# A change to a kernel

A Trainium2 kernel in Tile. Each change is traced through the code before it is run; then its result is given, and at the end why.

## The inputs

From the reference program:

~~~python
D_MODEL = 1024
BATCH = 1
SEQ = 256
DEPTH = 2
GRID_W = 64
CTX_LEN = 256
HEAD_DIM = 64
N_FREQ = HEAD_DIM // 4
ROPE_BASE = 10000.0
Q_BLOCK = 128
BRANCH_WIDTH = D_MODEL // 2
N_BRANCHES = 3
A_Q_HEADS = BRANCH_WIDTH // HEAD_DIM
A_KV_HEADS = 2
A_GROUP = A_Q_HEADS // A_KV_HEADS
B_DV = 128
B_HEADS = BRANCH_WIDTH // B_DV
B_DK = 64
GLA_RANK = 16
GLA_TAU = 16.0
GLA_CHUNK = 64
C_HEADS = BRANCH_WIDTH // (2 * HEAD_DIM)
FFN_DIM = 2816
CONV_WIDTH = 3
ADA_CHUNKS = 6
EPS = 1e-6
PROJ_SIZES = (
    A_Q_HEADS * HEAD_DIM, A_KV_HEADS * HEAD_DIM, A_KV_HEADS * HEAD_DIM,
    B_HEADS * B_DK, B_HEADS * B_DK, B_HEADS * B_DV, B_HEADS * B_DV,
    2 * GLA_RANK,
    C_HEADS * 2 * HEAD_DIM, C_HEADS * 2 * HEAD_DIM, C_HEADS * 2 * HEAD_DIM,
    N_BRANCHES * D_MODEL,
)
PROJ_TOTAL = sum(PROJ_SIZES)
SPLIT_POINTS = tuple(int(v) for v in np.cumsum(PROJ_SIZES)[:-1])
kernel_name = 'hybrid_gated_parallel_mixer_dit_block'
_drawn_inputs = setup_inputs
def setup_inputs(seed: int = 0) -> dict:
    key = jax.random.key(seed)
    ks = jax.random.split(key, 20)
    nrm = jax.random.normal
    f = jnp.float32
    return {
        'x': nrm(ks[0], (BATCH, SEQ, D_MODEL), f),
        'c': nrm(ks[1], (BATCH, D_MODEL), f),
        'ctx': nrm(ks[2], (BATCH, CTX_LEN, D_MODEL), f),
        'c_ctx': nrm(ks[3], (D_MODEL,), f),
        'ada_w': nrm(ks[4], (DEPTH, D_MODEL, ADA_CHUNKS * D_MODEL), f) * (0.5 * D_MODEL ** -0.5),
        'ada_b': 0.02 * nrm(ks[5], (DEPTH, ADA_CHUNKS * D_MODEL), f),
        'norm_g': 1.0 + 0.05 * nrm(ks[6], (DEPTH, 4, D_MODEL), f),
        'w_in': nrm(ks[7], (DEPTH, D_MODEL, PROJ_TOTAL), f) * D_MODEL ** -0.5,
        'qk_norm_a': 1.0 + 0.05 * nrm(ks[8], (DEPTH, 2, HEAD_DIM), f),
        'gla_w_decay': nrm(ks[9], (DEPTH, 2, GLA_RANK, B_HEADS * B_DK), f) * GLA_RANK ** -0.5,
        'gla_b_decay': 0.1 * nrm(ks[10], (DEPTH, 2, B_HEADS * B_DK), f),
        'gla_norm': 1.0 + 0.05 * nrm(ks[11], (DEPTH, B_DV), f),
        'diff_lambda': 0.1 * nrm(ks[12], (DEPTH, 4, HEAD_DIM), f),
        'diff_norm': 1.0 + 0.05 * nrm(ks[13], (DEPTH, 2 * HEAD_DIM), f),
        'w_branch': nrm(ks[14], (DEPTH, N_BRANCHES, BRANCH_WIDTH, D_MODEL), f) * BRANCH_WIDTH ** -0.5,
        'w_out': nrm(ks[15], (DEPTH, D_MODEL, D_MODEL), f) * D_MODEL ** -0.5,
        'w_ffn_in': nrm(ks[16], (DEPTH, D_MODEL, 2 * FFN_DIM), f) * D_MODEL ** -0.5,
        'ffn_conv_w': nrm(ks[17], (DEPTH, CONV_WIDTH, FFN_DIM), f) * CONV_WIDTH ** -0.5,
        'ffn_conv_b': 0.02 * nrm(ks[18], (DEPTH, FFN_DIM), f),
        'w_ffn_out': nrm(ks[19], (DEPTH, FFN_DIM, D_MODEL), f) * FFN_DIM ** -0.5,
    }
def setup_inputs(seed=0):
    import zlib
    import numpy as np
    out = dict(_drawn_inputs(seed))
    spreads = {}
    factors = {'qk_norm_a': 8.0,
     'gla_b_decay': 4.379,
     'gla_norm': 3.958,
     'diff_lambda': 4.279,
     'diff_norm': 3.148,
     'ffn_conv_b': 7.532}
    for name, (base, spread) in spreads.items():
        noise = np.random.default_rng([zlib.crc32(name.encode()), seed]).standard_normal(out[name].shape)
        drawn = base * np.exp(spread * noise) if base else spread * noise
        out[name] = __import__('jax').numpy.asarray(drawn.astype(out[name].dtype))
    for name, factor in factors.items():
        out[name] = (out[name] * factor).astype(out[name].dtype)
    return out
~~~

## The kernel

This version passes the check below. Parts that the changes do not touch are left out, as marked.

~~~python
# ... lines 1 to 7 stand in the diff
from concourse import mybir
F32 = mybir.dt.float32
F32R = mybir.dt.float32r
I32 = mybir.dt.int32
AF = mybir.ActivationFunctionType
ALU = mybir.AluOpType
AX = mybir.AxisListType
P = 128
D = 1024
KD = D // P
SEQ = 256
CTX = 256
T = SEQ + CTX
DEPTH = 2
HD = 64
GRID_W = 64
N_FREQ = 16
ROPE_BASE = 10000.0
FFN = 2816
# ... lines 27 to 41 stand in the diff
    plan = []
# ... lines 43 to 49 stand in the diff
        for kind, n in (("qb", 2), ("kb", 2), ("ka", 1), ("qa", 4), ("kc", 4), ("qc", 4), ("gb", 4)):
            for m in range(n):
                if l or (kind, m) not in SLICED:
                    plan.append(((l, kind, m), KD * P))
        for d in range(KD):
            for n in (1, 0, 2):
                plan.append(((l, "gt", n, d), KD * P))
                plan.append(((l, "br", n, d), 4 * P))
        for half in range(2):
            for k in range(0, KD, 2):
                plan.append(((l, "wo", half, k), D))
        for j in range(NF):
            plan.append(((l, "fg", j), KD * P))
            plan.append(((l, "fv", j), KD * P))
        for half in range(2):
            for k in range(0, NF, 2):
                plan.append(((l, "fo", half, k), D))
    return plan
def weight_offsets():
    off, at = {}, 0
    for key, n in weight_plan():
        off[key] = (at, n)
        at += P * n
    return off, at
def stationary(w):
    k, c = w.shape
    return w.reshape(k // P, P, c).transpose(1, 0, 2).reshape(P, -1)
def pack_weights(w_in, w_branch, w_out, w_ffn_in, w_ffn_out):
    off, total = weight_offsets()
    flat = np.empty(total, np.float32)
    for key, (at, n) in off.items():
        l, kind = key[:2]
        wi = w_in[l]
# ... lines 83 to 89 stand in the diff
            a = wi[:, c0:c0 + P]
        elif kind == "br":
            a = w_branch[l, key[2]][:, key[3] * P:(key[3] + 1) * P]
        elif kind == "s":
            a = np.concatenate([wi[key[2] * P:(key[2] + 1) * P, OFF[x] + m * P:OFF[x] + (m + 1) * P] for x, m in SLICED], 1)
        elif kind == "fg":
            a = w_ffn_in[l][:, key[2] * P:(key[2] + 1) * P]
        elif kind == "fv":
            a = w_ffn_in[l][:, FFN + key[2] * P:FFN + (key[2] + 1) * P]
        elif kind in ("wo", "fo"):
            a = (w_out if kind == "wo" else w_ffn_out)[l][key[3] * P:(key[3] + 2) * P, key[2] * 512:(key[2] + 1) * 512]
        else:
            c0 = OFF[kind] + key[2] * P
            a = wi[:, c0:c0 + P]
        flat[at:at + P * n] = stationary(a).reshape(-1)
    return flat
def shape_constants():
    c = np.zeros((P, C_N), np.float32)
    t = np.arange(P)
# ... lines 109 to 111 left out
    c[:, C_ID:C_ID + P] = np.eye(P)
# ... lines 113 to 116 left out
    pos = np.arange(SEQ)
    row, col = (pos // GRID_W).astype(np.float32), (pos % GRID_W).astype(np.float32)
    inv = (np.float32(ROPE_BASE) ** (-np.arange(N_FREQ, dtype=np.float32) / np.float32(N_FREQ))).astype(np.float32)
    for p in range(P):
        d = p % HD
        ang = ((row if d < 32 else col) * inv[d % 16]).astype(np.float32)
        c[p, C_COS:C_COS + SEQ] = np.cos(ang)
        c[p, C_SIN:C_SIN + SEQ] = np.sin(ang) * (-1.0 if d % 32 < 16 else 1.0)
    c[:HD, C_HO] = 1.0
    c[HD:, C_HO + 1] = 1.0
    m = np.stack([same & le, same & ge], 1).astype(np.int32)
    return c, m.reshape(P, 2 * P)
def pack_small(l, norm_g, ada_b, conv_w, conv_b, qk_g, gla_g, lam, diff_g):
    v = np.empty((P, L_N), np.float32)
    v[:, L_G:L_G + 32] = norm_g[l].reshape(4 * KD, P).T
    v[:, L_AB:L_AB + 48] = ada_b[l].reshape(48, P).T
    v[:, L_CW:L_CW + 66] = conv_w[l].reshape(3 * NF, P).T
    v[:, L_CB:L_CB + 22] = conv_b[l].reshape(NF, P).T
    v[:, L_GQ] = np.tile(qk_g[l, 0], 2)
    v[:, L_GK] = np.tile(qk_g[l, 1], 2)
    v[:, L_GLA] = gla_g[l]
    v[:, L_DIF] = diff_g[l]
    v[:, L_LAM:L_LAM + 256] = lam[l].reshape(1, 256)
    return v
def pack_decay(l, w, b):
    a = np.zeros((33, 4, 2, HD), np.float32)
    for s in range(2):
        a[16 * s:16 * s + 16, :, s, :] = w[l, s].reshape(16, 4, HD)
        a[32, :, s, :] = b[l, s].reshape(4, HD)
# ... lines 146 to 154 stand in the diff
        self.cp = pool("const", bufs=1)
        self.sm = pool("small", bufs=6)
        self.wp = pool("weights", bufs=3)
        self.ap = pool("act", bufs=1)
        self.psp = pool("psp", bufs=8 - MM_BANKS, space=bass.MemoryType.PSUM)
        self.mmp = pool("mmp", bufs=MM_BANKS, space=bass.MemoryType.PSUM)
        self.n = 0
        cp = self.cp
        self.ccs = cp.tile([P, KD, 2], F32, name="ccs")
        nc.sync.dma_start(self.ccs, cc)
        self.ident = cp.tile([P, P], F32, name="ident")
        nc.sync.dma_start(self.ident, consts[:, C_ID:C_ID + P])
        self.S = [cp.tile([P, L_LAM], F32, name=f"S{l}") for l in range(DEPTH)]
        nc.sync.dma_start(self.S[0], small[0, :, :L_LAM])
        self.C = cp.tile([P, C_TRI - C_COS], F32, name="C")
        self.mhalf = cp.tile([P, 16], F32, name="mhalf")
        nc.vector.memset(self.mhalf, -0.5)
# ... lines 172 to 177 stand in the diff
        self.ggla = [cp.tile([P, 1], F32, name=f"ggla{l}") for l in range(DEPTH)]
        self.scol = cp.tile([P, KD, 32], F32, name="scol")
        nc.vector.memset(self.scol, 0.0)
        e = self.sm.tile([P, KD, 2], F32, tag="cc", name="cce")
        nc.scalar.activation(e, self.ccs, AF.Exp, scale=-1.0)
        e2 = self.sm.tile([P, KD, 2], F32, tag="cc", name="cce2")
        nc.vector.tensor_scalar_add(e2, e, 1.0)
# ... lines 185 to 190 stand in the diff
        for l in range(DEPTH):
            self.lambdas(l)
    def nm(self, s):
        self.n += 1
        return f"{s}_{self.n}"
    def raw(self, n):
        return self.wp.tile([P, WCH], F32, tag="raw", name=self.nm("raw"), bufs=5)[:, :n]
    def ps(self):
        return self.psp.tile([P, 512], F32, tag="ps", name=self.nm("ps"))
    def mm(self):
        return self.mmp.tile([P, 512], F32, tag="mm", name=self.nm("mm"))
    def st(self, n=4):
        return self.sm.tile([P, 8], F32, tag="st", name=self.nm("st"), bufs=24)[:, :n]
    def lambdas(self, l):
        nc = self.nc
        lp = self.raw(256)
        nc.sync.dma_start(lp, self.d["small"][l, :, L_LAM:])
        lp = lp.rearrange("p (a d) -> p a d", a=4)
        pr = self.sm.tile([P, 2, HD], F32, tag="lamp", name=self.nm("lamp"), bufs=1)
        for i in range(2):
            nc.vector.tensor_mul(pr[:, i, :], lp[:, 2 * i, :], lp[:, 2 * i + 1, :])
        s = self.st(2)
        nc.vector.reduce_sum(s, pr, axis=AX.X)
        e = self.st(2)
        nc.scalar.activation(e, s, AF.Exp)
        init = 0.8 - 0.6 * math.exp(-0.3 * l)
        nc.vector.scalar_tensor_tensor(self.lam[l], e[:, 0:1], init, e[:, 1:2], ALU.add, ALU.subtract)
        nc.vector.tensor_scalar_mul(self.ggla[l], self.S[l][:, L_GLA:L_GLA + 1], 0.5)
        nc.vector.tensor_scalar_mul(self.gdif[l], self.S[l][:, L_DIF:L_DIF + 1], 1.0 - init)
    def ada_unit(self, l, cols, raw=None):
        nc = self.nc
        bank = self.ps()
        acc = bank[:, :P]
        nj = sum(n for _, n in cols) // P
        kb = 8 // nj
        for k2 in range(0, KD, kb):
            r = (raw or self.raw)(1024).rearrange("p (k c) -> p k c", k=kb)
            at = 0
            for c0, n in cols:
                nc.sync.dma_start(r[:, :, at:at + n], self.d["ada"][l, k2 * P:(k2 + kb) * P, c0:c0 + n].rearrange("(k p) c -> p k c", p=P))
                at += n
            for k in range(kb):
                for j in range(nj):
                    nc.tensor.matmul(acc[32 * j:32 * j + 32, :], self.scol[:, k2 + k, :], r[:, k, j * P:(j + 1) * P],
                                     start=k2 + k == 0, stop=k2 + k == KD - 1, skip_group_check=True)
            yield 460
        rows = self.sm.tile([P, P], F32, tag="arow", name=self.nm("arow"), bufs=2)
        nc.vector.tensor_copy(rows[:32 * nj], acc[:32 * nj])
        tp = bank[:, P:P + 32 * nj]
        nc.tensor.transpose(tp, rows[:32 * nj], self.ident[:32 * nj, :32 * nj])
        self.ada_end(l, cols, tp.rearrange("p (j r) -> p j r", j=nj)[:, :, 0:2])
    def ada_end(self, l, cols, src):
        nc = self.nc
        j = 0
        for c0, n in cols:
            b, w = c0 // P, n // P
# ... lines 247 to 291 stand in the diff
        raw = self.raw(n)
        nc.sync.dma_start(raw, self.d["wflat"][at:at + P * n].rearrange("(p f) -> p f", p=P))
        with self.tc.high_priority() if urgent else nullcontext():
            h = self.wp.tile([P, WCH], F32R, tag="wh", name=self.nm("wh"))[:, :n]
            nc.scalar.copy(h, raw)
            lo = self.wp.tile([P, WCH], F32R, tag="wl", name=self.nm("wl"))[:, :n]
            nc.vector.tensor_sub(lo, raw, h.bitcast(F32))
        return h, lo
    def split(self, h, lo, x):
        self.nc.scalar.copy(h, x)
        self.nc.vector.tensor_sub(lo, x, h.bitcast(F32))
    def proj(self, ps, w, xh, xl, nk, first=True, last=True):
# ... lines 304 to 309 left out
    def proj_steps(self, ps, w, xh, xl, nk):
        n = ps.shape[1]
        for k in range(nk):
            self.proj(ps, [a[:, k * P:(k + 1) * P] for a in w], lambda i: xh(k), lambda i: xl(k), 1, k == 0, k == nk - 1)
            yield 1.25 * n
    def rstd(self, ms, n):
        r = self.st(n)
        self.nc.gpsimd.tensor_tensor(r, ms, self.mhalf[:, :n], ALU.pow)
        return r
    def square_sums(self, junk, x, out):
        self.nc.scalar.activation(junk, x, AF.Square, scale=D ** -0.5, accum_out=out)
# ... lines 321 to 330 left out
        ps = self.ps().rearrange("p (i c) -> p i c", i=2)
# ... lines 332 to 352 left out
        for half in range(2):
# ... lines 354 to 360 left out
        self.square_sums(tp.tile([P, 512], F32, tag="junk", name=self.nm("junk"), bufs=1), y, s[:, i:i + 1])
# ... lines 362 to 366 left out
    def outputs(self, key, nk, x, tp, gains, order, fill=iter(())):
        y, part = {}, {}
        def half(i, gs):
# ... lines 370 to 398 left out
        self.nc.tensor.matmul(ps, xh, wh, start=first, stop=False)
        self.nc.tensor.matmul(ps, xh, wl, start=False, stop=False)
        self.nc.tensor.matmul(ps, xl, wh, start=False, stop=last)
# ... lines 402 to 433 left out
    def transposed(self, wk, p, nkeys, eng):
# ... lines 435 to 439 left out
        if eng:
            nc.scalar.copy(pt, tp[:, :nkeys])
# ... lines 442 to 444 left out
    def headnorm(self, wk, o, rs):
        nc = self.nc
        nq = o.shape[1]
        on = wk.tile([P, nq, P], F32, tag="on", name=self.nm("on"), bufs=1)
        nc.vector.tensor_tensor(on, o, rs.unsqueeze(2).to_broadcast([P, nq, P]), ALU.mult)
        sq = wk.tile([P, nq, P], F32, tag="osq", name=self.nm("osq"), bufs=1)
        nc.scalar.activation(sq, on, AF.Square)
        ss = self.st(nq)
        nc.vector.reduce_sum(ss, sq, axis=AX.X)
        ms = self.st(nq)
        nc.gpsimd.tensor_scalar(ms, ss, 1.0 / P, EPS, ALU.mult, ALU.add)
        r = self.rstd(ms, nq)
        nc.vector.tensor_tensor(on, on, r.unsqueeze(2).to_broadcast([P, nq, P]), ALU.mult)
        return on
    def headnorm_out(self, on, yh, yl, gain):
        nc = self.nc
        nq = on.shape[1]
        tp = self.ps()[:, :nq * P]
        for q in range(nq):
            nc.tensor.transpose(tp[:, q * P:(q + 1) * P], on[:, q, :], self.ident)
        nc.scalar.activation(yh, tp, AF.Copy, scale=gain)
        nc.vector.scalar_tensor_tensor(yl, tp, gain, yh.bitcast(F32), ALU.mult, ALU.subtract)
    def vproj(self, l, u, V, blocks, tiles=range(4)):
        nc = self.nc
# ... lines 469 to 484 stand in the diff
        ps = self.mm()[:, :c1 - c0]
        self.proj(ps, self.weights(key), lambda k: uh[:, k, c0:c1], lambda k: ul[:, k, c0:c1], KD)
        return ps
    def uproj_steps(self, key, u, c0, c1):
        uh, ul = u
        ps = self.mm()[:, :c1 - c0]
        yield from self.proj_steps(ps, self.weights(key), lambda k: uh[:, k, c0:c1], lambda k: ul[:, k, c0:c1], KD)
        return ps
    def head_scale(self, wk, ps, n):
        nc = self.nc
        nt = n // P
        sq = wk.tile([P, T], F32, tag="sq", name=self.nm("sq"), bufs=1)[:, :n]
        nc.scalar.activation(sq, ps, AF.Square)
        bank = self.ps()
        for t in range(nt):
            nc.tensor.matmul(bank[32 * t:32 * t + 32, :P], self.C[:, C_HO - C_COS:C_HO - C_COS + 32], sq[:, t * P:(t + 1) * P], start=True, stop=True, skip_group_check=True)
        rows = self.sm.tile([P, P], F32, tag="arow", name=self.nm("rows"), bufs=2)
        nc.vector.tensor_copy(rows[:32 * nt], bank[:32 * nt, :P])
        st = bank[:, P:P + 32 * nt]
        nc.tensor.transpose(st, rows[:32 * nt], self.ident[:32 * nt, :32 * nt])
        ms = self.st(2 * nt)
        nc.vector.tensor_scalar(ms.rearrange("p (t e) -> p t e", e=2), st.rearrange("p (t r) -> p t r", r=32)[:, :, 0:2], 1.0 / HD, EPS, ALU.mult, ALU.add)
        return self.rstd(ms, 2 * nt)
    def softmax_unit(self, wk, s, nk, bias, scale, acc):
        p = wk.tile([P, 512], F32, tag="p", name=self.nm("p"), bufs=4)[:, :nk]
        self.nc.scalar.activation(p, s, AF.Exp, bias=bias, scale=scale, accum_out=acc)
# ... lines 511 to 518 left out
    def attention_a(self, l, wk, u, V, yA, q0, nq):
# ... lines 520 to 522 left out
        ps = self.uproj((l, "ka", 0), u, 0, T)
        rk = self.head_scale(wk, ps, T)
        kx = wk.tile([P, T], F32, tag="x", name=self.nm("kx"), bufs=2)
        nc.scalar.activation(kx, ps, AF.Copy, scale=self.S[l][:, L_GK:L_GK + 1])
# ... lines 527 to 547 left out
        def end(m, o, sums):
            rs = self.st(2 * nqt)
            nc.vector.reciprocal(rs, sums)
            bc = self.broadcast(rs, nqt)
            y = wk.tile([P, T], F32, tag="on", name=self.nm("on"), bufs=1)[:, :nq]
            nc.scalar.copy(y, bc)
            nc.vector.tensor_mul(y, y, o)
            self.split(yA[0][:, m, :], yA[1][:, m, :], y)
# ... lines 556 to 582 left out
    def attention_c(self, l, wk, u, V, yC, q0, nq):
# ... lines 584 to 602 left out
        def end(m, on):
            self.headnorm_out(on, yC[0][:, m, :], yC[1][:, m, :], self.gdif[l])
# ... lines 605 to 656 left out
    def gla_decay(self, l, ek, V):
        nc = self.nc
        t0 = ek.tile([P, 512], F32, tag="ee", name=self.nm("t0"), bufs=2)
        nc.gpsimd.dma_start(t0, self.d["consts"][:, C_TRI:])
        tri = ek.tile([P, 512], F32R, tag="tri", name=self.nm("tri"))
        nc.vector.tensor_copy(tri, t0)
        raw = ek.tile([P, 512], F32, tag="ee", name=self.nm("w2"), bufs=2)[:98]
        nc.gpsimd.dma_start(raw, self.d["decay"][l])
        w2 = ek.tile([P, 512], F32R, tag="ee", name=self.nm("w2"), bufs=2)[:98]
        nc.scalar.copy(w2, raw)
        nc.vector.tensor_sub(w2[64:97], raw[64:97], w2[64:97].bitcast(F32))
        rT = ek.tile([P, T], F32R, tag="ee", name=self.nm("rT"), bufs=2)[:98]
        nc.vector.tensor_copy(rT[96:98], self.ones[96:98, 0:1].to_broadcast([2, T]))
        tp = self.ps()[:32, :]
        for t in range(4):
            nc.tensor.transpose(tp[:, t * P:(t + 1) * P], V[:, t, V_RB:V_RB + 32], self.ident)
        nc.scalar.copy(rT[:32], tp)
        nc.scalar.copy(rT[64:96], tp)
        nc.vector.tensor_sub(rT[32:64], tp, rT[:32].bitcast(F32))
        gh = ek.tile([P, 4, 512], F32R, tag="gh", name=self.nm("gh"))
        gl = ek.tile([P, 4, 512], F32R, tag="gl", name=self.nm("gl"))
        e = ek.tile([P, 4, 512], F32, tag="ke", name=self.nm("e"))
        z = []
        for t in range(4):
            z.append(self.ps())
            nc.tensor.matmul(z[t], rT[:, t * P:(t + 1) * P], w2, start=True, stop=True)
            nc.scalar.activation(e[:, t, :], z[t], AF.Abs)
        nc.scalar.activation(e, e, AF.Exp, scale=-1.0)
        nc.scalar.activation(e, e, AF.Ln, bias=1.0)
        for t in range(4):
            nc.vector.scalar_tensor_tensor(e[:, t, :], z[t], 0.0, e[:, t, :], ALU.min, ALU.subtract)
            self.split(gh[:, t, :], gl[:, t, :], e[:, t, :])
        return gh, gl, tri
    def gla(self, l, wk, ek, V, decay, Q, K, gs, yB, full, q0):
# ... lines 691 to 722 left out
        def finish(on, h, g):
# ... lines 724 to 726 left out
            cc = slice(g * CTX - q0, (g + 1) * CTX - q0)
# ... lines 728 to 730 left out
        for g in range(2):
            want = full or g == 1
            for h in range(4):
# ... lines 734 to 736 left out
                G = go.rearrange("p (t c) -> p t c", t=2)
# ... lines 738 to 814 left out
    def gates(self, l, sp, u, upto, q0, nq):
        while len(self.sig) < upto:
            n, d = divmod(len(self.sig), KD)
            ps = yield from self.uproj_steps((l, "gt", (1, 0, 2)[n], d), u, q0, q0 + nq)
            self.sig.append(sp.tile([P, nq], F32, tag="sig", name=self.nm("sig"), bufs=4 * T // nq))
            self.nc.scalar.activation(self.sig[-1], ps, AF.Tanh, scale=0.5)
    def merge(self, l, sp, u, i, y, acc, q0, nq, mg=None):
        nc = self.nc
        ahead = 4 * T // nq - 1
        for d in range(KD):
            yield from self.gates(l, sp, u, min(KD * i + d + 1 + ahead, 3 * KD), q0, nq)
            s = self.sig[KD * i + d]
            pb = self.mm()[:, :nq]
            yield from self.proj_steps(pb, self.weights((l, "br", (1, 0, 2)[i], d)), lambda k: y[0][:, k, :], lambda k: y[1][:, k, :], 4)
            if i == 0:
                nc.vector.scalar_tensor_tensor(acc[:, d, :], s, 1.0, pb, ALU.add, ALU.mult)
            else:
                nc.vector.scalar_tensor_tensor(s, s, 1.0, pb, ALU.add, ALU.mult)
                nc.gpsimd.tensor_add(acc[:, d, :], acc[:, d, :], s)
            if mg is not None:
                nc.scalar.mul(mg[0][:, d, :], acc[:, d, :], 0.5)
                nc.vector.scalar_tensor_tensor(mg[1][:, d, :], acc[:, d, :], 0.5, mg[0][:, d, :].bitcast(F32), ALU.mult, ALU.subtract)
    @staticmethod
    def mix(a, b, ratio):
        due = 0.0
        for c in a:
            yield c
            due += c * ratio
            while due > 0:
                f = next(b, None)
                if f is None:
                    break
# ... lines 847 to 852 stand in the diff
    def ffn_pair(self, l, fp, j, v, a, c0, n, q0, share=False, urgent=True):
        nc = self.nc
        vh, vl = v
        xs = lambda t: (lambda k: t[:, k, c0:c0 + n])
        pg = self.mm()
        pv = pg[:, n:] if share else self.ps()[:, :n]
        pg = pg[:, :n]
        self.proj(pg, self.weights((l, "fg", j), urgent), xs(vh), xs(vl), KD)
        cw = lambda i: self.S[l][:, L_CW + i * NF + j:L_CW + i * NF + j + 1]
        t = fp.tile([P, T], F32, tag="ft", name=self.nm("ft"), bufs=2)[:, :n]
        nc.scalar.activation(t, pg, AF.Identity, bias=self.S[l][:, L_CB + j:L_CB + j + 1], scale=cw(1))
        t3 = t.rearrange("p (g c) -> p g c", c=SEQ)
        g3 = pg.rearrange("p (g c) -> p g c", c=SEQ)
        nc.vector.scalar_tensor_tensor(t3[:, :, 1:], g3[:, :, :SEQ - 1], cw(0), t3[:, :, 1:], ALU.mult, ALU.add)
        nc.vector.scalar_tensor_tensor(t3[:, :, :SEQ - 1], g3[:, :, 1:], cw(2), t3[:, :, :SEQ - 1], ALU.mult, ALU.add)
        s = t
        nc.scalar.activation(s, t, AF.Silu)
        self.proj(pv, self.weights((l, "fv", j), urgent), xs(vh), xs(vl), KD)
# ... lines 871 to 876 left out
    def act(self):
        return [self.ap.tile([P, KD, T], F32R, tag=f"act{i}", name=self.nm("act")) for i in range(2)]
    def layer(self, l, u, finish):
        nc, tc = self.nc, self.tc
        full = l < DEPTH - 1
        self.deep = not full
        q0, nq = (0, T) if full else (CTX, SEQ)
        groups = (0, 1) if full else (1,)
        near, far = ("left", "right") if full else ("right", "left")
        pool = lambda n, side=near: tc.tile_pool(name=f"{n}{l}", bufs=1, reuse_waits="tile", side=side)
        split = lambda p, n: [p.tile([P, 4, nq], F32R, name=self.nm(n)) for _ in range(2)]
        run = lambda it: [None for _ in it]
        left, right = ExitStack(), ExitStack()
        with ExitStack() as gst, ExitStack() as bst:
            self.sig = []
            sp = left.enter_context(pool("sig"))
            qp = gst.enter_context(pool("q"))
            wk = gst.enter_context(pool("g"))
            gs = wk.tile([P, 4, nq], F32, tag="gs", name=self.nm("gs"))
            if l == 0:
                q2, k2, ek = self.startup(u, qp, gs, gst, pool)
            else:
                q2 = [self.heads_twice(qp, "qb", self.uproj((l, "qb", m), u, q0, T), HD ** -0.5) for m in range(2)]
# ... lines 900 to 928 stand in the diff
                nc.gpsimd.dma_start(self.hL, self.d["x"].rearrange("(t p) d -> p t d", p=P))
            mst = ExitStack()
            gp = mst.enter_context(pool("mg", far))
            mg = [gp.tile([P, KD, nq], F32R, name=self.nm("mg")) for i in range(2)]
            run(self.merge(l, sp, u, 2, yC, acc, q0, nq, mg))
            left.close()
        fst = ExitStack()
        fp = fst.enter_context(pool("f"))
        hs = {1: [self.hL[:, t, :] for t in range(2)]}
        if full:
            hC = fp.tile([P, 2, D], F32, name=self.nm("hC"))
            nc.gpsimd.dma_start(hC, self.d["ctxt"].rearrange("(t p) d -> p t d", p=P))
            hs[0] = [hC[:, t, :] for t in range(2)]
        rows = {}
        v = self.act()
        def gains():
            yield
            for g in groups:
                rows[g] = self.gate_rows(fp, l, "G1", g)
                yield
        early = range(3 if full else 0)
# ... lines 950 to 956 stand in the diff
        apool = ast.enter_context(pool("a", far))
        a = {}
        def new(j):
            if j not in a:
                a[j] = [apool.tile([P, SEQ], F32, name=self.nm("ac")) if full else None, *(apool.tile([P, SEQ], F32R, name=self.nm("al")) for _ in range(2))]
            return a[j]
        for g in groups:
            for t in range(2):
                self.post_end(*part[g, t], hs[g][t])
            self.norm_in(fp, l, g, hs[g], "A2", 24, v)
            for j in early:
                self.ffn_pair(l, fp, j, v, new(j), g * CTX, CTX, q0, True, j >= 2)
        rows = {g: self.gate_rows(fp, l, "G2", g) for g in groups}
        due = 0
        for j in range(NF):
            if j not in early:
                self.ffn_pair(l, fp, j, v, new(j), q0, nq, q0, urgent=full or j >= 4)
                due += 1.25
                while due >= 1:
                    due -= 1
                    next(ada, None)
        if full:
            u = self.act()
        def inner(g, k):
            if g:
                return a[k][1:]
            h, lo = (fp.tile([P, CTX], F32R, tag=n, name=self.nm(n), bufs=2) for n in ("ah", "al"))
            nc.scalar.copy(h, a[k][0])
            nc.gpsimd.tensor_sub(lo, a[k][0], h.bitcast(F32))
            return h, lo
        part = self.outputs((l, "fo"), NF, inner, fp, rows, groups[::-1], ada)
        run(ada)
        ast.close()
        def finish(g):
            for t in range(2):
                self.post_end(*part[g, t], hs[g][t])
                if not full:
                    nc.sync.dma_start(self.d["out"][t * P:(t + 1) * P, :], hs[g][t])
            if full:
                self.norm_in(fp, l + 1, g, hs[g], "A1", 0, u)
# ... lines 997 to 999 left out
        return u, finish
    def startup(self, u, qp, gs, st, pool):
        nc = self.nc
        with pool("start") as sp:
            raw = lambda n: sp.tile([P, 1024], F32, tag="araw", name=self.nm("araw"), bufs=6)
            xs = sp.tile([P, 4, D], F32, name="xs")
            hs = {g: [xs[:, 2 * g + t, :] for t in range(2)] for g in range(2)}
            acc = [(self.mm if i < MM_BANKS else self.ps)() for i in range(len(SLICED))]
            def ada(m, n):
                for _ in self.ada_unit(0, ((P * m, P * n), (D + P * m, P * n)), raw):
                    pass
            ada(0, 1)
            for g, src in enumerate((self.d["ctxt"], self.d["x"])):
                nc.sync.dma_start(xs[:, 2 * g:2 * g + 2], src.rearrange("(t p) d -> p t d", p=P))
                for h in hs[g]:
                    junk = sp.tile([P, D], F32, name=self.nm("junk"), bufs=1, tag="junk")
                    self.scaled(h, self.rms(junk, h), h)
            ada(1, 1)
            for m in range(KD):
                wh, wl = self.weights((0, "s", m))
                if m in (0, 1, 3):
                    ada({0: 2, 1: 4, 3: 6}[m], 2)
                elif m == 4:
                    self.later_constants()
                for i in (0, 1) if m == 0 else (m + 1,) if m < KD - 1 else ():
                    self.prenorm(sp, 0, (i,), hs, "A1", 0, u)
                for i, ps in enumerate(acc):
                    c = slice(i * P, (i + 1) * P)
                    nc.tensor.matmul(ps, wh[:, c], u[0][:, m, :], start=m == 0, stop=False)
                    nc.tensor.matmul(ps, wh[:, c], u[1][:, m, :], start=False, stop=False)
                    nc.tensor.matmul(ps, wl[:, c], u[0][:, m, :], start=False, stop=m == KD - 1)
        ek = st.enter_context(pool("e"))
        K = [self.heads_twice(ek, "kb", acc[m], 1.0) for m in range(2)]
        Q = [self.heads_twice(qp, "qb", acc[2 + m], HD ** -0.5) for m in range(2)]
        for m in range(2):
            self.gate_b(gs, m, acc[4 + m])
        return Q, K, ek
    def run(self):
        u, finish = self.act(), None
        for l in range(DEPTH):
            u, finish = self.layer(l, u, finish)
def kernel(**inputs):
    import concourse.bacc as bacc
    from concourse.bass_utils import run_bass_kernel_spmd
    a = {k: np.asarray(v) for k, v in inputs.items()}
    feat = lambda t: np.ascontiguousarray(t.T.reshape(KD, P, -1).transpose(1, 0, 2))
    consts, masks = shape_constants()
    arrays = {
        "x": np.ascontiguousarray(a["x"][0]),
        "ctxt": np.ascontiguousarray(a["ctx"][0]),
        "cc": feat(np.stack([a["c_ctx"], a["c"][0]], 0)),
        "consts": consts,
        "masks": masks,
        "small": np.stack([pack_small(l, a["norm_g"], a["ada_b"], a["ffn_conv_w"], a["ffn_conv_b"], a["qk_norm_a"],
                                      a["gla_norm"], a["diff_lambda"], a["diff_norm"]) for l in range(DEPTH)]),
# ... lines 1055 to 1060 stand in the diff
    aps["out"] = nc.dram_tensor("out_y", (SEQ, D), F32, kind="ExternalOutput").ap()
    with tile.TileContext(nc) as tc, ExitStack() as ctx:
        Net(ctx, tc, **aps).run()
    r = run_bass_kernel_spmd(nc, [{f"in_{n}": v for n, v in arrays.items()}], core_ids=[0])
    y = r.results[0]["out_y"]
    return y.reshape(1, SEQ, D)
~~~

## The check

Each version is built for the chip and then run in the instruction-level simulator with its race detector on. The run must end, and the outputs must be finite and agree with the reference within bounds. A version can fail by a data race, a semaphore race, a deadlock, NaN or inf, wrong values, a read of memory that it has not written, or a refusal by the build. The simulator fills memory that was never written with NaN and refuses most reads of bytes that still belong to an earlier tile. Tile gives a tile its slot at its first write; tiles of one tag take their slots in the order in which the code first writes them, while other ready work may be reordered; a deadlock over slots is found when the kernel is built.

## Change 1, to the kernel above

~~~diff
--- before.py
+++ after.py
@@ -1,7 +1,7 @@
 import math
 from contextlib import ExitStack, nullcontext
 from functools import partial
-from itertools import chain
+from itertools import chain, islice
 import numpy as np
 import concourse.bass as bass
 import concourse.tile as tile
@@ -27,15 +27,15 @@
 NF = FFN // P
 CH = 64
 EPS = 1e-6
-VCOLS = 1184
-VBLK = VCOLS // 4
+VW = (272, 272, 320, 320)
+VFROM = (0, 272, 544, 864)
 WCH = 1024
 MM_BANKS = 3
 VK = ((0, 3), (3, 6), (6, 8))
 OFF = {"qa": 0, "ka": 512, "va": 640, "qb": 768, "kb": 1024, "vb": 1280, "gb": 1792,
        "rb": 2304, "qc": 2336, "kc": 2848, "vc": 3360, "gt": 3872}
 SLICED = (("kb", 0), ("kb", 1), ("qb", 0), ("qb", 1), ("gb", 0), ("gb", 1))
-V_VB, V_RB, V_VA, V_VC = 0, 512, 544, 672
+V_VB, V_RB, V_VA, V_VC = 0, 512, 0, 128
 C_ID, C_COS, C_SIN, C_HO, C_TRI, C_TRSF, C_TRSB, C_N = 0, 128, 384, 640, 672, 928, 1056, 1184
 L_G, L_AB, L_CW, L_CB, L_GQ, L_GK, L_GLA, L_DIF, L_LAM, L_N = 0, 32, 80, 146, 168, 169, 170, 171, 172, 428
 def weight_plan():
@@ -43,7 +43,7 @@
     for l in range(DEPTH):
         for b in range(4):
             for i, (k0, k1) in enumerate(VK):
-                plan.append(((l, "v", b, i), (k1 - k0) * VBLK))
+                plan.append(((l, "v", b, i), (k1 - k0) * VW[b]))
         if l == 0:
             for k in range(KD):
                 plan.append(((l, "s", k), 6 * P))
@@ -83,7 +83,7 @@
         if kind == "v":
             cols = np.concatenate([np.arange(OFF["vb"], OFF["vb"] + 512), np.arange(OFF["rb"], OFF["rb"] + 32),
                                    np.arange(OFF["va"], OFF["va"] + 128), np.arange(OFF["vc"], OFF["vc"] + 512)])
-            cols = cols[key[2] * VBLK:(key[2] + 1) * VBLK]
+            cols = cols[VFROM[key[2]]:VFROM[key[2]] + VW[key[2]]]
             a = wi[VK[key[3]][0] * P:VK[key[3]][1] * P][:, cols]
         elif kind == "gt":
             c0 = OFF["gt"] + key[2] * D + key[3] * P
@@ -146,9 +146,9 @@
     a = a.reshape(33, 512)
     return np.concatenate([a[:32], a[:32], a, a[32:]])
 class Net:
-    def __init__(self, ctx, tc, x, ctxt, cc, consts, masks, small, decay, wflat, ada, out):
+    def __init__(self, ctx, tc, x, ctxt, cc, consts, masks, small, decay, wflat, ada, adat, out):
         self.tc, self.nc, self.ctx = tc, tc.nc, ctx
-        self.d = dict(x=x, ctxt=ctxt, cc=cc, consts=consts, masks=masks, small=small, decay=decay, wflat=wflat, ada=ada, out=out)
+        self.d = dict(x=x, ctxt=ctxt, cc=cc, consts=consts, masks=masks, small=small, decay=decay, wflat=wflat, ada=ada, adat=adat, out=out)
         self.woff, _ = weight_offsets()
         nc = self.nc
         pool = lambda name, **k: ctx.enter_context(tc.tile_pool(name=name, **k))
@@ -172,6 +172,7 @@
         self.ones = cp.tile([P, 32], F32, name="ones")
         nc.vector.memset(self.ones, 1.0)
         self.MV = [cp.tile([P, 48, 2], F32, name=f"MV{l}") for l in range(DEPTH)]
+        nc.gpsimd.memset(self.MV[1], 0.0)
         self.G = [{k: cp.tile([P, KD, 2], F32, name=f"{k}{l}") for k in ("A1", "G1", "A2", "G2")} for l in range(DEPTH)]
         self.lam = [cp.tile([P, 1], F32, name=f"lam{l}") for l in range(DEPTH)]
         self.gdif = [cp.tile([P, 1], F32, name=f"gdif{l}") for l in range(DEPTH)]
@@ -185,6 +186,15 @@
         e3 = self.sm.tile([P, KD, 2], F32, tag="cc", name="cce3")
         nc.vector.reciprocal(e3, e2)
         nc.vector.tensor_mul(self.scol[:, :, 0:2], self.ccs, e3)
+        self.sdram = pool("dram", bufs=1, space=bass.MemoryType.DRAM).tile([2, D], F32, name="sdram")
+        with nc.allow_non_contiguous_dma(reason="2048 floats"):
+            for g in range(2):
+                nc.gpsimd.dma_start(self.sdram[g].rearrange("(k p) -> p k", p=P), self.scol[:, :, g])
+    def silu_rows(self, pool, streams):
+        rows = pool.tile([P, len(streams), D], F32, tag="srow", name=self.nm("srow"), bufs=1)
+        for i, g in enumerate(streams):
+            self.nc.gpsimd.dma_start(rows[:, i], self.sdram[g].partition_broadcast(P))
+        return rows
     def later_constants(self):
         self.nc.sync.dma_start(self.S[1], self.d["small"][1, :, :L_LAM])
         self.nc.sync.dma_start(self.C, self.d["consts"][:, C_COS:C_TRI])
@@ -247,45 +257,30 @@
             nc.vector.tensor_tensor(self.MV[l][:, b:b + w, :], src[:, j:j + w], self.S[l][:, L_AB + b:L_AB + b + w].unsqueeze(2).to_broadcast([P, w, 2]), ALU.add)
             j += w
             kind, m0 = divmod(b, KD)
-            m1 = m0 + w
-            gain = lambda i: self.S[l][:, L_G + KD * i + m0:L_G + KD * i + m1].unsqueeze(2).to_broadcast([P, w, 2])
-            if kind in (1, 4):
-                nc.vector.scalar_tensor_tensor(self.G[l]["A1" if kind == 1 else "A2"][:, m0:m1, :], self.MV[l][:, b:b + w, :], 1.0, gain(kind // 2), ALU.add, ALU.mult)
-            elif kind in (2, 5):
-                nc.vector.tensor_tensor(self.G[l]["G1" if kind == 2 else "G2"][:, m0:m1, :], self.MV[l][:, b:b + w, :], gain(1 if kind == 2 else 3), ALU.mult)
+            self.ada_gains(l, kind, m0, m0 + w)
+    def ada_gains(self, l, kind, m0, m1):
+        nc = self.nc
+        w = m1 - m0
+        mv = self.MV[l][:, KD * kind + m0:KD * kind + m1, :]
+        gain = lambda i: self.S[l][:, L_G + KD * i + m0:L_G + KD * i + m1].unsqueeze(2).to_broadcast([P, w, 2])
+        if kind in (1, 4):
+            nc.vector.scalar_tensor_tensor(self.G[l]["A1" if kind == 1 else "A2"][:, m0:m1, :], mv, 1.0, gain(kind // 2), ALU.add, ALU.mult)
+        elif kind in (2, 5):
+            nc.vector.tensor_tensor(self.G[l]["G1" if kind == 2 else "G2"][:, m0:m1, :], mv, gain(1 if kind == 2 else 3), ALU.mult)
     def ada_units(self, l, units):
         return chain(*(self.ada_unit(l, ((512 * i, 512),)) for i in units))
-    def ada_sums(self, pool, l, units):
-        nc = self.nc
-        done = None
-        def end(i, acc):
-            bank = self.ps()
-            for g in range(2):
-                for j in range(2):
-                    r = slice(64 * g + 32 * j, 64 * g + 32 * j + 32)
-                    nc.tensor.matmul(bank[r, :P], self.ones, acc[:, g, j * P:(j + 1) * P], start=True, stop=True, skip_group_check=True)
-            rows = self.sm.tile([P, P], F32, tag="arow", name=self.nm("arow"), bufs=2)
-            nc.vector.tensor_copy(rows, bank[:, :P])
-            nc.tensor.transpose(bank[:, P:2 * P], rows, self.ident)
-            self.ada_end(l, ((256 * i, 256),), bank[:, P:2 * P].rearrange("p (g j r) -> p j g r", g=2, j=2)[:, :, :, 0])
-        for i in units:
-            acc = pool.tile([P, 2, 256], F32, tag="aacc", name=self.nm("aacc"), bufs=2)
-            for k2 in range(0, KD, 4):
-                r = self.raw(1024).rearrange("p (k c) -> p k c", k=4)
-                nc.sync.dma_start(r, self.d["ada"][l, k2 * P:(k2 + 4) * P, 256 * i:256 * i + 256].rearrange("(k p) c -> p k c", p=P))
-                for k in range(4):
-                    for g in range(2):
-                        s = self.scol[:, k2 + k, g:g + 1]
-                        if k2 + k == 0:
-                            nc.vector.tensor_scalar_mul(acc[:, g], r[:, k], s)
-                        else:
-                            nc.vector.scalar_tensor_tensor(acc[:, g], r[:, k], s, acc[:, g], ALU.mult, ALU.add)
-                if done:
-                    end(*done)
-                done = None
-                yield 460
-            done = i, acc
-        end(*done)
+    def ada_dots(self, pool, l, blocks, streams):
+        nc = self.nc
+        rows = self.silu_rows(pool, streams)
+        for b in blocks:
+            r = self.raw(D)
+            nc.sync.dma_start(r, self.d["adat"][l, b])
+            for i, g in enumerate(streams):
+                junk = pool.tile([P, D], mybir.dt.bfloat16, tag="junk", name=self.nm("adot"), bufs=1)
+                nc.vector.tensor_tensor_reduce(junk, r, rows[:, i], 1.0, self.S[l][:, L_AB + b:L_AB + b + 1], ALU.mult, ALU.add, self.MV[l][:, b, g:g + 1])
+            if b % KD == KD - 1 and 1 in streams:
+                self.ada_gains(l, b // KD, 0, KD)
+            yield 1500
     def weights(self, key, urgent=True):
         nc = self.nc
         at, n = self.woff[key]
@@ -469,16 +464,17 @@
         uh, ul = u
         for b in blocks:
             ws = [self.weights((l, "v", b, i)) for i in range(len(VK))]
+            n = VW[b]
             for t in tiles:
-                ps = self.mm()[:, :VBLK]
+                ps = self.mm()[:, :n]
                 for k in range(KD):
                     h, lo = ws[k // 3]
-                    c = slice((k % 3) * VBLK, (k % 3 + 1) * VBLK)
+                    c = slice((k % 3) * n, (k % 3 + 1) * n)
                     tt = slice(t * P, (t + 1) * P)
                     nc.tensor.matmul(ps, uh[:, k, tt], h[:, c], start=k == 0, stop=False)
                     nc.tensor.matmul(ps, uh[:, k, tt], lo[:, c], start=False, stop=False)
                     nc.tensor.matmul(ps, ul[:, k, tt], h[:, c], start=False, stop=k == KD - 1)
-                nc.scalar.copy(V[:, t, b * VBLK:(b + 1) * VBLK], ps)
+                nc.scalar.copy(V[b // 2][:, t, b % 2 * n:(b % 2 + 1) * n], ps)
                 yield 3000
     def uproj(self, key, u, c0, c1):
         uh, ul = u
@@ -847,6 +843,17 @@
                 due -= f
                 yield f
         yield from b
+    @staticmethod
+    def beside(a, b, every=3800):
+        due = 0.0
+        for c in a:
+            yield c
+            due += c
+            while due >= every:
+                due -= every
+                next(b, None)
+        for _ in b:
+            pass
     def weave(self, lead, fill, ratio):
         for _ in self.mix(lead, fill, ratio):
             pass
@@ -900,29 +907,29 @@
                 run(self.gates_b(l, u, gs, range(4), q0, nq))
                 finish(0)
                 ek = gst.enter_context(pool("e"))
-            V = right.enter_context(pool("v", far)).tile([P, 4, VCOLS], F32, name=self.nm("V"))
+            V = [st.enter_context(pool(n, side)).tile([P, 4, w], F32, name=self.nm(n)) for st, n, side, w in ((gst, "vb", near, 2 * VW[0]), (right, "va", far, 2 * VW[2]))]
             yB = split(bst.enter_context(pool("yb", far)), "yB")
             run(self.vproj(l, u, V, (1,)))
             if l:
                 k2 = [self.heads_twice(ek, "kb", self.uproj((l, "kb", m), u, 0, T), 1.0) for m in range(2)]
-                decay = self.gla_decay(l, ek, V)
+                decay = self.gla_decay(l, ek, V[0])
                 run(self.vproj(l, u, V, (0,)))
             else:
                 run(self.vproj(l, u, V, (0,)))
-                decay = self.gla_decay(l, ek, V)
+                decay = self.gla_decay(l, ek, V[0])
             pre = iter(()) if l else self.gates_b(l, u, gs, (2, 3), q0, nq)
-            ada = lambda r: self.ada_units(l, r) if full else iter(())
-            self.weave(self.gla(l, wk, ek, V, decay, q2, k2, gs, yB, full, q0), chain(pre, self.vproj(l, u, V, (2, 3)), self.gates(l, sp, u, 4 * T // nq, q0, nq)), (1.3, 1.4)[l])
+            self.weave(self.gla(l, wk, ek, V[0], decay, q2, k2, gs, yB, full, q0), chain(pre, self.vproj(l, u, V, (2, 3)), self.gates(l, sp, u, 4 * T // nq, q0, nq)), (1.3, 1.4)[l])
             gst.close()
             ap = left.enter_context(pool("acc"))
+            ada = self.ada_dots(ap, l, range(16, 48), (0, 1)) if full else iter(())
             acc = ap.tile([P, KD, nq], F32, name=self.nm("acc"))
             yA = split(left.enter_context(pool("ya")), "yA")
             with pool("wa") as wk:
-                self.weave(self.attention_a(l, wk, u, V, yA, q0, nq), self.mix(self.merge(l, sp, u, 0, yB, acc, q0, nq), ada(range(4, 8)), 0.3), (1.2, 1.87)[l])
+                self.weave(self.attention_a(l, wk, u, V[1], yA, q0, nq), self.beside(self.merge(l, sp, u, 0, yB, acc, q0, nq), islice(ada, 16)), (1.2, 1.87)[l])
             bst.close()
             yC = split(left.enter_context(pool("yc")), "yC")
             with pool("wc") as wk:
-                self.weave(self.attention_c(l, wk, u, V, yC, q0, nq), self.mix(self.merge(l, sp, u, 1, yA, acc, q0, nq), ada(range(8, 12)), 0.3), (1.03, 0.34)[l])
+                self.weave(self.attention_c(l, wk, u, V[1], yC, q0, nq), self.beside(self.merge(l, sp, u, 1, yA, acc, q0, nq), ada), (1.03, 0.34)[l])
             right.close()
             if full:
                 self.hL = self.ctx.enter_context(pool("hl", far)).tile([P, 2, D], F32, name="hL")
@@ -950,7 +957,7 @@
         at = lambda g: slice(g * CTX - q0, (g + 1) * CTX - q0)
         part = self.outputs((l, "wo"), KD, lambda g, k: (mg[0][:, k, at(g)], mg[1][:, k, at(g)]), fp, rows, groups, gains())
         mst.close()
-        ada = chain(self.ada_units(l + 1, range(2)), self.ada_sums(fp, l + 1, range(4, 20))) if full else self.ada_units(l, range(10, 12))
+        ada = chain(self.ada_units(l + 1, range(2)), self.ada_dots(fp, l + 1, range(8, 16), (0,)), self.ada_dots(fp, l + 1, range(8, 40), (1,))) if full else self.ada_units(l, range(10, 12))
         for _ in range(8 if full else 12):
             next(ada, None)
         ast = ExitStack()
@@ -1055,6 +1062,7 @@
         "decay": np.stack([pack_decay(l, a["gla_w_decay"], a["gla_b_decay"]) for l in range(DEPTH)]),
         "wflat": pack_weights(a["w_in"], a["w_branch"], a["w_out"], a["w_ffn_in"], a["w_ffn_out"]),
         "ada": np.ascontiguousarray(a["ada_w"]),
+        "adat": np.ascontiguousarray(a["ada_w"].transpose(0, 2, 1)).reshape(DEPTH, 48, P, D),
     }
     nc = bacc.Bacc("TRN2", target_bir_lowering=False, num_devices=1)
     aps = {n: nc.dram_tensor(f"in_{n}", v.shape, mybir.dt.from_np(v.dtype), kind="ExternalInput").ap() for n, v in arrays.items()}
~~~

### Trace

1. The hunks in order.
- Imports add `islice`. `VW`/`VFROM` replace `VBLK`; `V_VA`, `V_VC` become 0, 128. `weight_plan` and `pack_weights` follow.
- `__init__` takes `adat`, memsets `MV[1]`, and makes the DRAM tile `sdram` with two GpSimd DMAs. `silu_rows` is new: tag `srow`, one buffer.
- `ada_gains` is split from `ada_end`. `ada_dots` replaces `ada_sums`; it uses tags `raw`, `srow`, `junk`.
- `vproj` writes a list `V`. `beside` is new.
- `layer` opens pools `vb` (near, `gst`) and `va` (far, `right`), creates `ada` from pool `acc`, and changes the fills and the layer-1 chain. `kernel` adds the array `adat`.

2. Column blocks. `VFROM` is 0, 272, 544, 864 with widths 272, 272, 320, 320. The last block ends at 1184, the full 512+32+128+512. Blocks 0 and 1 hold vb and rb, exactly 544 columns, so `V_RB = 512` ends at 544. Blocks 2 and 3 hold va and vc: 128+512 = 640, so `V_VA = 0` and `V_VC = 128` are right inside `V[1]`. The largest `v` weight piece is 3*320 = 960 floats, within `WCH` 1024. A PSUM output of 320 fp32 is 1280 bytes, within one 2 KiB bank.

3. `vproj` by hand. For b=1, n=272, the target is `V[0][:, t, 272:544]`; for b=0 it is 0:272; b=2 gives `V[1]` 0:320; b=3 gives 320:640. With k=7, `ws[2]` is read at `(7 % 3) * n` = n..2n, and that piece has two k blocks. Host packing and device slices agree.

4. Who reads V early? `gla_decay` reads `V[0]` columns 512:544, written by block 1, which is run first in both layers. The first weave drains `self.vproj(l, u, V, (2, 3))` before attention takes `V[1]`, since `mix` ends in `yield from b`. The inner lines of `gla` and attention are left out; they receive the matching half under the offset names. Closed on the printed lines.

5. Pool nesting. Near side: `sig`, `q`, `g`, `e`, `vb`, the last four in `gst`, closed in reverse order. Far side: `va` in `right`, then `yb` in `bst`; `bst.close()` precedes `right.close()`. Does anything use `V[0]` after `gst.close()`? Both attentions take `V[1]`, and `yB` lives in another pool. Closed.

6. Late allocation. The generator for `ada_dots(ap, ...)` first executes inside the weave of attention a, after pools `ya` and `wa` opened above `acc`. Is that growth below an open pool harmful? `sp` gets its `sig` tiles the same way while `q` and `g` sit above, and the pass pipeline places the slots when the context exits, by symbolic tiles. The pool stays open until `left.close()`, after both attentions. No live range is cut.

7. Space. During `gla` the V total is 8704 + 10240 = 18944 bytes, equal to the old 4*1184*4. During attention in layer 0, `vb` is gone (-8704), and `srow` adds 2*4096 and `junk` 2048 (+10240): net growth 1536 bytes per partition. The `wa` and `wc` contents are partly left out, so the total cannot be formed. In the FFN pool, `aacc` took 2*2048 = 4096; `srow` with one stream takes 4096. The bf16 junk of 1024 elements is 2048 bytes, the size of the `[P, 512]` F32 junk in the same tag with `bufs=1`.

8. The DRAM round trip. `scol[:, :, 0:2]` is written by `tensor_mul` before the DMAs. The source `scol[:, :, g]` is [128, 8]; `sdram[g]` viewed as "p k" is [128, 8], and feature k*128+p lands at k*128+p. The short runs stand under `allow_non_contiguous_dma`. Could the broadcast read overtake the write? The Trainium skill's DMA page says two DMAs on one queue are not ordered and the completion semaphore is needed. `sdram` is a pool tile, so the write-to-read dependency is traced and waited on. Closed by the `.tile([2, D], F32, name="sdram")` line.

9. The dot. `adat[l, b]` is rows b*128..b*128+127 of the transposed weights, each 1024 features, so partition p holds output column b*128+p. `rows[:, i]` is [128, 1024] of silu. The reduce multiplies, scales by 1.0, starts from `S[l][:, L_AB + b]` and writes `MV[l][:, b, g]`. `ada_b` packed as `reshape(48, P).T` matches. The operands sit in SBUF on Vector with full partitions, starting in one quadrant, and the immediate and the [P, 1] scalar are usual kinds. The elementwise output is bf16 junk, never read; the sum goes to fp32. Would the builder object to bf16 beside an add reduction? The destination of the sum is `MV`, F32; the Trainium skill does not say what the builder tests. This stays a small residue.

10. Coverage in layer 0. Startup writes blocks 0..15. The dots cover 16..47 for both streams: `islice(ada, 16)` runs 16..31, stopping at the yield after block 31, by which time gains for kinds 2 and 3 were issued (kind 3 has none). The second `beside` runs 32..47 with gains at 39 and 47. `beside` ends with `for _ in b: pass`, and `weave` exhausts it. `G1` is read later by `gate_rows`. All written. Here `i` equals `g`, since `streams` is (0, 1).

11. Layer 1. Units 0 and 1 write blocks 0..7 in eight yields, the eight `next` calls. Then stream 0 gets 8..15 without gains, and stream 1 gets 8..39 with gains at 15, 23, 31, 39. At 15 both columns of kind 1 are real. At 23 and later `ada_gains` reads column 0, never computed: is it NaN? `nc.gpsimd.memset(self.MV[1], 0.0)` supplies zero, issued before any write, and the tile dependency orders it against Vector. Those column-0 gains belong to the context stream, which layer 1 does not use after attention, as `groups = (1,)`. Blocks 40..47 come from `ada_units(1, range(10, 12))`. `S[1]` arrives in `later_constants` during startup. `run(ada)` finishes the chain before `finish`.

12. Slots. The second `silu_rows` takes the single `srow` slot after block 15 of stream 0. Every earlier reader is already issued in the code, and none depends on the new row. `raw` has five slots, and each `raw` tile of `ada_dots` is released by one or two reductions. No cycle appears. The removed `ada_sums` took its own PSUM use and ones matmuls with it, and no outside wait.

13. Forecast. Nothing met so far fails on any schedule. The remaining doubts are the builder's view of the bf16 reduction output and 1536 bytes more in attention. The riskiest new access is the read of uncomputed column 0 of `MV[1]` in `ada_gains`, closed by the memset. A pass is expected.

Verdict before the run: it passes the check (chance of passing: 77 in 100).

### Result

The version passed the check.

## Why change 1 passed

A near version was refused by the build:

~~~text
ValueError: Not enough space for pool "yb0" with 16 kb per partition, max_allocated=0 in MemoryType.SB. There was 8.03125 kb per partition left
  Pool allocated at kernel.py:909
  line 1069, in kernel: with tile.TileContext(nc) as tc, ExitStack() as ctx:
~~~

From that version to this one (the hunks that bear on the fault; 9 others are left out):

~~~diff
--- before.py
+++ after.py
@@ -187,13 +187,13 @@
         nc.vector.reciprocal(e3, e2)
         nc.vector.tensor_mul(self.scol[:, :, 0:2], self.ccs, e3)
-        self.srow = cp.tile([P, 2, D], F32, name="srow")
-    def silu_rows(self):
-        nc = self.nc
-        for g in range(2):
-            for half in range(2):
-                ps = self.ps()
-                for j in range(4):
-                    nc.tensor.transpose(ps[:, j * P:(j + 1) * P], self.scol[:, 4 * half + j, g:g + 1].to_broadcast([P, P]), self.ident)
-                nc.scalar.copy(self.srow[:, g, half * 512:(half + 1) * 512], ps)
+        self.sdram = pool("dram", bufs=1, space=bass.MemoryType.DRAM).tile([2, D], F32, name="sdram")
+        with nc.allow_non_contiguous_dma(reason="2048 floats"):
+            for g in range(2):
+                nc.gpsimd.dma_start(self.sdram[g].rearrange("(k p) -> p k", p=P), self.scol[:, :, g])
+    def silu_rows(self, pool, streams):
+        rows = pool.tile([P, len(streams), D], F32, tag="srow", name=self.nm("srow"), bufs=1)
+        for i, g in enumerate(streams):
+            self.nc.gpsimd.dma_start(rows[:, i], self.sdram[g].partition_broadcast(P))
+        return rows
     def later_constants(self):
         self.nc.sync.dma_start(self.S[1], self.d["small"][1, :, :L_LAM])
@@ -270,13 +270,14 @@
     def ada_units(self, l, units):
         return chain(*(self.ada_unit(l, ((512 * i, 512),)) for i in units))
-    def ada_dots(self, l, blocks, streams):
-        nc = self.nc
+    def ada_dots(self, pool, l, blocks, streams):
+        nc = self.nc
+        rows = self.silu_rows(pool, streams)
         for b in blocks:
             r = self.raw(D)
             nc.sync.dma_start(r, self.d["adat"][l, b])
-            for g in streams:
-                junk = self.sm.tile([P, D], F32, tag="adot", name=self.nm("adot"), bufs=1)
-                nc.vector.tensor_tensor_reduce(junk, r, self.srow[:, g], 1.0, self.S[l][:, L_AB + b:L_AB + b + 1], ALU.mult, ALU.add, self.MV[l][:, b, g:g + 1])
-            if b % KD == KD - 1:
+            for i, g in enumerate(streams):
+                junk = pool.tile([P, D], mybir.dt.bfloat16, tag="junk", name=self.nm("adot"), bufs=1)
+                nc.vector.tensor_tensor_reduce(junk, r, rows[:, i], 1.0, self.S[l][:, L_AB + b:L_AB + b + 1], ALU.mult, ALU.add, self.MV[l][:, b, g:g + 1])
+            if b % KD == KD - 1 and 1 in streams:
                 self.ada_gains(l, b // KD, 0, KD)
             yield 1500
@@ -906,27 +908,27 @@
                 finish(0)
                 ek = gst.enter_context(pool("e"))
-            V = right.enter_context(pool("v", far)).tile([P, 4, VCOLS], F32, name=self.nm("V"))
+            V = [st.enter_context(pool(n, side)).tile([P, 4, w], F32, name=self.nm(n)) for st, n, side, w in ((gst, "vb", near, 2 * VW[0]), (right, "va", far, 2 * VW[2]))]
             yB = split(bst.enter_context(pool("yb", far)), "yB")
             run(self.vproj(l, u, V, (1,)))
             if l:
                 k2 = [self.heads_twice(ek, "kb", self.uproj((l, "kb", m), u, 0, T), 1.0) for m in range(2)]
-                decay = self.gla_decay(l, ek, V)
+                decay = self.gla_decay(l, ek, V[0])
                 run(self.vproj(l, u, V, (0,)))
             else:
                 run(self.vproj(l, u, V, (0,)))
-                decay = self.gla_decay(l, ek, V)
+                decay = self.gla_decay(l, ek, V[0])
             pre = iter(()) if l else self.gates_b(l, u, gs, (2, 3), q0, nq)
-            ada = lambda r: self.ada_dots(l, r, (0, 1)) if full else iter(())
-            self.weave(self.gla(l, wk, ek, V, decay, q2, k2, gs, yB, full, q0), self.beside(chain(pre, self.vproj(l, u, V, (2, 3)), self.gates(l, sp, u, 4 * T // nq, q0, nq)), ada(range(16, 28))), (1.3, 1.4)[l])
+            self.weave(self.gla(l, wk, ek, V[0], decay, q2, k2, gs, yB, full, q0), chain(pre, self.vproj(l, u, V, (2, 3)), self.gates(l, sp, u, 4 * T // nq, q0, nq)), (1.3, 1.4)[l])
             gst.close()
             ap = left.enter_context(pool("acc"))
+            ada = self.ada_dots(ap, l, range(16, 48), (0, 1)) if full else iter(())
             acc = ap.tile([P, KD, nq], F32, name=self.nm("acc"))
             yA = split(left.enter_context(pool("ya")), "yA")
             with pool("wa") as wk:
-                self.weave(self.attention_a(l, wk, u, V, yA, q0, nq), self.beside(self.merge(l, sp, u, 0, yB, acc, q0, nq), ada(range(28, 40))), (1.2, 1.87)[l])
+                self.weave(self.attention_a(l, wk, u, V[1], yA, q0, nq), self.beside(self.merge(l, sp, u, 0, yB, acc, q0, nq), islice(ada, 16)), (1.2, 1.87)[l])
             bst.close()
             yC = split(left.enter_context(pool("yc")), "yC")
             with pool("wc") as wk:
-                self.weave(self.attention_c(l, wk, u, V, yC, q0, nq), self.beside(self.merge(l, sp, u, 1, yA, acc, q0, nq), ada(range(40, 48))), (1.03, 0.34)[l])
+                self.weave(self.attention_c(l, wk, u, V[1], yC, q0, nq), self.beside(self.merge(l, sp, u, 1, yA, acc, q0, nq), ada), (1.03, 0.34)[l])
             right.close()
             if full:
~~~

Space in layer 0 was the easiest thing to break. The near version held `self.srow = cp.tile([P, 2, D], F32, name="srow")` (8192 bytes) in the const pool, and `junk` tag `adot` in `self.sm` (4096 bytes). Both live for the whole kernel. The message leaves 8.03125 KiB where `yb0` asks for 16, a shortage of 7.96875 KiB.

This version takes both out of the permanent pools, 12 KiB in all, so about 20.03 KiB stand free there and 4.03 remain after `yb0`. Splitting V changes nothing at that point: 8704 + 10240 = 18944 bytes, as before.

The rows and the bf16 junk now open in `acc`, through `ada = self.ada_dots(ap, ...)`, after `gst.close()`. They cost 8192 + 2048 bytes. The `vb` half is placed in `gst`, so it gives back 8704 first and attention grows by only 1536 bytes.

The deciding rule comes from the message: a pool must fit beside all pools open at the same time. The read of the uncomputed context column is not refused because `nc.gpsimd.memset(self.MV[1], 0.0)` covers that column, and values hold because `sdram` is a pool tile whose write and broadcast reads are ordered by Tile.

On a chip. No chip run of this version is shown, and a pass in the simulator leaves that open.

The trace in hindsight. The forecast was right. One detail of step 11 is off: `ada_unit` writes its blocks only after its last yield, so the eight `next` calls leave blocks 4..7 of unit 1 to the ninth call. The chain is still finished by `run(ada)`, so nothing follows from it. Step 7 did most for it: its 18944, 10240 and 1536 bytes all recount, as do the 4096 bytes for both `aacc` and the one-stream `srow`. It called the attention total unformable, and the slack there is still not printed; the pass shows only that it fits. Step 11 closed the risk of the unwritten read with the memset. The pass settles the doubt of step 9: the builder accepts the bf16 elementwise output beside an fp32 sum. Step 6 rested partly on a guess about when slots are placed, and step 4 on left-out lines of `gla` and attention.

To carry over. When a change adds buffers that serve only some phases, add up their bytes in the tightest phase of the pool they are opened in, and check which pool closes before they open to pay for them.
